# A change to a kernel

A Trainium2 kernel in raw Bass. Each change is traced through the code before it is run; then its result is given, and at the end why.

## The inputs

From the reference program:

~~~python
D_MODEL = 1024
BATCH = 1
SEQ = 256
DEPTH = 2
HEAD_DIM = 64
N_HEADS_DIFF = 4
N_HEADS_FOX = 4
N_HEADS_SB = 4
N_HEADS_DSA = 4
N_IDX_HEADS = 8
IDX_DIM = 64
TOPK_MAX = 256
ROPE_THETA = 500000.0
ROPE_DIM = HEAD_DIM // 4
Q_BLOCK = 128
D_FF = 2816
N_BRANCH = 4
NORM_EPS = 1e-6
SUBLN_EPS = 1e-5
W_DIFF = N_HEADS_DIFF * 2 * HEAD_DIM
W_FOX = N_HEADS_FOX * HEAD_DIM
W_SB = N_HEADS_SB * HEAD_DIM
W_DSA = N_HEADS_DSA * HEAD_DIM
IN_SPLITS = (
    W_DIFF, W_DIFF, W_DIFF,
    W_FOX, W_FOX, W_FOX, N_HEADS_FOX,
    W_SB, W_SB, W_SB,
    W_DSA, W_DSA, W_DSA, N_IDX_HEADS * IDX_DIM, IDX_DIM, N_IDX_HEADS,
)
IN_WIDTH = sum(IN_SPLITS)
DEPTH_2 = 1
CTX_LEN = 256
GRID_W = 64
H_A = 4
DK_A = 128
DV_A = 128
C_A = H_A * DV_A
SHORT_CONV = 5
CHUNK = 64
H_B = 8
N_B = 64
C_B = H_B * N_B
LORA_W = 64
LORA_A = 64
LORA_G = 128
A_COLS = 4 * C_A + 4 * H_A
B_COLS = 3 * C_B + 2 * LORA_W + 2 * LORA_A + LORA_G
IN_COLS = A_COLS + B_COLS + 2 * D_MODEL
N_GROUPS = 4
TOP_K = 2
def setup_inputs(seed=0):
    out = dict(first_inputs(seed))
    for name, value in second_inputs(seed + 1).items():
        if name != "x":
            out[name + "_2"] = value
    return out
def setup_inputs(seed=0):
    import zlib
    import numpy as np
    out = dict(_drawn_inputs(seed))
    spreads = {}
    factors = {'ffn1_norm': 3.379,
     'mix_norm': 2.924,
     'lam_q2': 7.79,
     'lam_k2': 3.192,
     'diff_gain': 5.582,
     'b_gate': 8.0,
     'ffn2_norm': 4.225,
     'ada_b_2': 5.162,
     'norm_mix_g_2': 3.646,
     'gdn_a_log_2': 3.123,
     'gdn_onorm_g_2': 7.61,
     'rwkv_w2_2': 6.528,
     'rwkv_a0_2': 8.0,
     'rwkv_k_k_2': 35.024,
     'rwkv_k_a_2': 4.048,
     'rwkv_lnx_g_2': 64.0,
     'rwkv_lnx_b_2': 64.0,
     'router_grp_b_2': 200.0,
     'router_exp_b_2': 56.832,
     'c_ctx_2': 4.399,
     'norm_ffn_g_2': 8.0,
     'router_grp_2': 4.484,
     'router_exp_2': 4.494,
     'moe_w_gate_2': 4.345,
     'moe_w_up_2': 4.003,
     'moe_w_down_2': 4.021}
    for name, (base, spread) in spreads.items():
        noise = np.random.default_rng([zlib.crc32(name.encode()), seed]).standard_normal(out[name].shape)
        drawn = base * np.exp(spread * noise) if base else spread * noise
        out[name] = __import__('jax').numpy.asarray(drawn.astype(out[name].dtype))
    for name, factor in factors.items():
        out[name] = (out[name] * factor).astype(out[name].dtype)
    return out
~~~

## The kernel

This version passes the check below. Parts that the changes do not touch are left out, as marked.

~~~python
import math
from contextlib import ExitStack
import numpy as np
import concourse.bass as bass
from concourse import mybir
F32 = mybir.dt.float32
F32R = mybir.dt.float32r
I32 = mybir.dt.int32
ALU = mybir.AluOpType
ACT = mybir.ActivationFunctionType
AXX = mybir.AxisListType.X
T = 256
DM = 1024
KD = 8
FF = 2816
NFF = 22
NEG = -1.0e30
# ... lines 18 to 24 stand in the diff
C_IND = 2560
C_NUM = 2562
C_I64, C_P64, C_Q64, C_L64 = 2690, 2754, 3010, 3138
C_SEL = 3906
NC = 3908
def constants():
    j = np.arange(128)[:, None]
    t = np.arange(128)[None, :]
    one = np.ones((128, 128))
    out = np.zeros((128, NC), np.float32)
    def put(at, *mats):
# ... lines 36 to 42 stand in the diff
    same = j // 64 == t // 64
    put(C_RW, -DECAY * same * ((j < t) - 0.5), -DECAY * same * ((j <= t) - 0.5),
        -DECAY * same * ((j > t) - 0.5), -DECAY * same * ((j >= t) - 0.5))
    j64, t64 = j % 64, t[:, 0:64]
    put(C_I64, j64 == t64)
    put(C_P64, j64 < t64, j64 <= t64, j64 > t64, j64 >= t64)
    put(C_Q64, j64 >= t64, j64 <= t64)
# ... lines 50 to 70 left out
class Counts:
# ... lines 72 to 79 left out
    def did(self, name, *key, by=1):
        count = SHARED.get(name, name)
        self.n[count] = self.n.get(count, 0) + by
        self.value[(name, *key)] = self.n[count]
        return self.sem(name), by
    def at(self, name, *key):
        return self.sem(name), self.known[(name, *key)] if self.known else 1
# ... lines 87 to 91 left out
    def wait_ge(self, sem, value):
        if self.seen.get(id(sem), 0) < value:
            self.engine.wait_ge(sem, value)
            self.seen[id(sem)] = value
NL = 2
NSLOT = 3
# ... lines 98 to 108 left out
ISV = {n for n, _, _ in V_SEGS}
# ... lines 110 to 114 left out
ROWS3 = [("ada_b_2", 48), ("c_2", 8), ("c_ctx_2", 8)]
A_Z, A_AB, B_0, G_0 = 1536, 2048, 2064, 3984
R_F1, R_MX, R_F2, R_FN, R_BG, R_DG = 0, 16, 32, 48, 56, 120
# ... lines 118 to 123 stand in the diff
def attention_order():
    order, count = [], {"gate": 0, "third": 0, "run": 0}
    last = dict(a=3, b=3, c=3, d=3, score=16, normalise=2)
    def gates(n):
        for _ in range(n):
# ... lines 129 to 172 left out
def program(nc, A, out, known):
    stack = ExitStack()
    with stack:
        counts = Counts(nc, stack, known)
        did, at, upto = counts.did, counts.at, counts.upto
        PE, DV, AC, PO, SP = (Queue(x) for x in (nc.tensor, nc.vector, nc.scalar, nc.gpsimd, nc.sync))
        V, S, P, M = nc.vector, nc.scalar, nc.gpsimd, nc.tensor
        def sb(name, col, shape, dt=F32):
            return nc.alloc_sbuf_tensor_at(name, [128, *shape], dt, offset=BASE + 4 * col)[:]
        CST = sb("CST", O_CST, [NC])
# ... lines 183 to 186 left out
        SM = sb("SM", O_SM, [1300])
# ... lines 188 to 203 left out
        def ps_of(*product):
            return PS[bank_of[product]]
# ... lines 206 to 220 left out
        def mm(o, lhsT, rhs, start, stop):
            return M.matmul(o, lhsT, rhs, start=start, stop=stop, skip_group_check=True)
# ... lines 223 to 229 left out
        def everyone(*marks):
            for x in (PE, DV, AC, PO):
                for mark in marks:
                    x.wait_ge(*at(*mark))
        jobs, job_no, ring_jobs = [], {}, [0]
        def job(key, fill, free, slot=None):
# ... lines 236 to 241 left out
            def f(slot):
                v = slot.rearrange("p (k g n) -> p k g n", k=KD, g=2)
                return [(v[:, :, 0, :], rows(w)[:, :, c:c + 256]),
                        (v[:, :, 1, :], rows(w)[:, :, FF + c:FF + c + 256])]
            return f
        def fill_k(w, k0, nk, c0, nc_):
            def f(slot):
                v = slot[:, 0:nk * nc_].rearrange("p (k n) -> p k n", k=nk)
                return [(v, rows(w)[:, k0:k0 + nk, c0:c0 + nc_])]
            return f
        def fill_by_row(w, nk, c0, nc_):
            def f(slot):
                v = slot[:, 0:nk * nc_].rearrange("p (k n) -> p k n", k=nk)
                return [(v[:, k], rows(w)[:, k, c0:c0 + nc_]) for k in range(nk)]
            return f
        def fill_two(l):
            def f(slot):
                v = slot.rearrange("p (b n) -> p b n", b=2)
                return [(v[:, i, :].rearrange("p (k n) -> p k n", k=2), rows(A[n][l]))
# ... lines 261 to 279 stand in the diff
        def jobs_ffn(f, wgu, wd):
            for j in range(11):
                job(("gu", f, j), fill_gu(wgu, 256 * j), ("low", f"f{f}", 2 * j + (1 if f else 2)))
                i = ada_at(f, 2 * j)
                if i is not None:
                    job(("ada", i), fill_k(A["ada_w_2"][0], 0, KD, 512 * i, 512), ("ada", i))
            for g in range(2):
                for i, (k0, nk) in enumerate(((0, 8), (8, 8), (16, 6))):
# ... lines 288 to 310 left out
        for u in range(2):
            job(("mgate", 0, u), fill_k(w2in, 0, KD, G_0 + 512 * u, 512), ("mgate", 0, 4 * u + 3))
            if u == 0:
                job(("o", 0), fill_k(A["w_o_a_2"][0], 0, 4, 0, DM), ("merge", 0, 7))
        one_by_one_from = len(jobs)
        for u in range(2):
            job(("mgate", 1, u), fill_by_row(w2in, KD, G_0 + 1024 + 512 * u, 512), ("mgate", 1, 4 * u + 3))
        job(("o", 1), fill_by_row(A["w_o_b_2"][0], 4, 0, DM), ("merge", 1, 7))
        one_by_one_to = len(jobs)
        for u in range(2):
            job(("out2", u), fill_k(A["w_out_2"][0], 0, KD, 512 * u, 512), ("out2", 4 * u + 3))
# ... lines 322 to 339 stand in the diff
                else:
                    for mark in opened.get(slot, ()):
                        SP.wait_ge(*at(*mark))
                holder[slot] = j
                for i, (dst, src) in enumerate(fill(slots[slot])):
                    if i and one_by_one_from <= j < one_by_one_to:
                        SP.wait_ge(*at(f"ring{slot}", j, i - 1))
                    nc.sync.dma_start(dst, src).then_inc(*did(f"ring{slot}", j, i, by=16))
                did(f"ring{slot}", j, by=0)
                sent[0] += 1
        class Stream:
# ... lines 351 to 353 left out
            def pair(self, h):
                _, (_, k, n, _, _) = self.halves[h]
# ... lines 356 to 374 left out
        class Split:
# ... lines 376 to 385 left out
            def first(self, part):
                PE.wait_ge(*at("low", self.name, part))
# ... lines 388 to 405 left out
        ANG = SM[:, 80:96].rearrange("p (t d) -> p t d", t=2)
# ... lines 407 to 410 left out
        RR = SM[:, 128:144].rearrange("p (t d) -> p t d", t=2)
        OWN_IN, IN_16, IN_32, OWN = SM[:, 32:48], SM[:, 48:56], SM[:, 56:60], SM[:, 64:80]
        ROWS = [ROWS1, ROWS2, ROWS3]
        n_rows = [sum(n for _, n in table) for table in ROWS]
        def row_loads(v):
            r = 0
            for name, n in ROWS[v]:
                ap = A[name]
                names = "abcd"[:len(ap.shape)]
                yield VR[v][r:r + n, :], ap.rearrange(f"{' '.join(names)} -> ({' '.join(names)})").rearrange(
                    "(r c) -> r c", c=128)
# ... lines 422 to 434 stand in the diff
            for i, n in enumerate(("lam_q1", "lam_k1", "lam_q2", "lam_k2")):
                load(LAMR[0:1, 2 * i:2 * i + 2, :], A[n].rearrange("(o l) d -> o l d", o=1))
            nc.sync.dma_start(POSI, A["positions"].rearrange("(t p) -> p t", p=128),
                              allow_slow_non_contiguous=True).then_inc(*did("late", by=16))
            load(BF, A["b_fgt"].rearrange("l h -> (l h)").partition_broadcast(128))
            load(RTW[:, :, 0:4], rows(A["router_grp_2"][0]))
            load(RTW[:, :, 4:36], rows(A["router_exp_2"][0]))
            load(RTB[:, 0:4], A["router_grp_b_2"][0].partition_broadcast(128))
            load(RTB[:, 4:36], A["router_exp_b_2"][0].partition_broadcast(128))
            load(DTB, A["gdn_dt_bias_2"][0].rearrange("d h -> (d h)").partition_broadcast(128))
            load(ALOG, A["gdn_a_log_2"][0].rearrange("d h -> (d h)").partition_broadcast(128))
        def turn(product, readers, src, among=every_bank):
# ... lines 447 to 451 left out
        def enter_pe():
            PE.wait_ge(*upto("first"))
# ... lines 454 to 508 left out
        def angle_dve(part):
# ... lines 510 to 518 left out
            for j, shift in ((part, 0.25 * part),):
# ... lines 520 to 528 left out
                src = ANG
                for cc in (c1, c2, c3):
# ... lines 531 to 533 left out
                    src = RR
# ... lines 535 to 543 left out
        def root_act(st, n, scale, eps, dst):
            AC.wait_ge(*at("sum", st))
            AC.wait_ge(*at("eps"))
            S.activation(dst, ps_of("sum", st)[:, 0:n], ACT.Sqrt, bias=eps, scale=scale).then_inc(*did("root", st))
        def root_dve(st, dst):
            DV.wait_ge(*at("root", st))
            V.reciprocal(dst, dst).then_inc(*did("rstd", st))
        class Head:
# ... lines 552 to 564 left out
            def square(self, k0, n):
                for k in range(k0, k0 + n):
                    S.activation(HA[:, k, :], XT[:, k, :], ACT.Square).then_inc(*did("squared", self.st, k))
# ... lines 568 to 593 left out
        def ffn(f, ws, head, then):
# ... lines 595 to 599 left out
            def tensor():
                for n in range(NFF):
                    parts = [ws.weights(n)] if n + f else []
# ... lines 603 to 730 left out
            def gpsimd():
                PO.wait_ge(*at("up", f, 0))
                if f == 3:
                    P.dma_start(HB.rearrange("p k n -> p (k n)").rearrange("p (t n) -> p t n", t=2), A["ctx_2"][0].rearrange(
                        "(t p) n -> p t n", p=128)).then_inc(*did("ctx", by=16))
# ... lines 736 to 761 left out
        def project(l, PQK, VN, TMP, forget, ws, head):
            SPB, FX, FA, FE, _ = forget
# ... lines 764 to 868 left out
        def attend(l, PQK, SG, VN, YT, ST, forget):
            ar = sb(f"AT{l}", STAGE + 13312, [13824])
            QKT = view(ar, 0, 25, T)
            EB, PTB = view(ar, 6400, 8, 384), view(ar, 9472, 8, 384)
            DUP, TMP = view(ar, 12544, 2, 128), view(ar, 12800, 1024)
            SPB, _, _, _, CQ = forget
# ... lines 875 to 877 left out
            SQ, R2 = QKT[:, 0:4, :], QKT[:, 4:8, :]
# ... lines 879 to 916 left out
            def third_pe(c):
# ... lines 918 to 923 left out
                ins.then_inc(*did("branch", l, 2, c))
            def third_dve(c):
                DV.wait_ge(*at("branch", l, 2, c))
                DV.wait_ge(*at("gated", l, 16 + c))
                V.tensor_tensor(HB[:, c, :], ps_of("branch", l, 2, c)[:, 0:T], SG[:, 16 + c, :], ALU.mult).then_inc(
                    *did("weighted", l, 2, c))
            def tensor():
# ... lines 931 to 942 left out
                mm(ps[:, 4:8], cst(C_TRI1), SPB[:, 1, :], False, True).then_inc(*did("cum", l))
                PE.wait_ge(*at("qk_a", l, 12))
                PE.wait_ge(*at("qk_v", l, 14))
                for kind, h, phase in order:
# ... lines 947 to 988 left out
                    elif kind in scored and phase == 2:
                        ps = bank(("turned", l, kind, h), ("probs", l, kind, h))
                        PE.wait_ge(*at("mixed", l, kind, h))
# ... lines 992 to 999 left out
                    elif kind == "c" and phase == 2:
# ... lines 1001 to 1005 left out
                        mm(ps[:, 256:384], cst(C_NGE), X[:, 256:384], True, True).then_inc(*did("after", l, h))
                    elif kind in "abcd" and phase == 3:
                        col, ne, rw, _ = v_of(kind, h)
# ... lines 1009 to 1013 left out
            def scalar():
# ... lines 1015 to 1021 left out
                for kind, h, phase in order:
# ... lines 1023 to 1031 left out
                    elif kind == "normalise" and phase == 0:
                        for h4 in range(4):
                            AC.wait_ge(*at("y", l, "a", h4))
                            S.activation(SQ[:, h4, :], YT[:, h4, :], ACT.Square).then_inc(*did("y_sq", l, h4))
# ... lines 1036 to 1064 left out
            def vector():
# ... lines 1066 to 1081 left out
                for kind, h, phase in order:
# ... lines 1083 to 1102 left out
                        V.tensor_tensor(Z, Z, ps_of("after", l, h)[:, 0:384], ALU.add).then_inc(*did("stuck_in", l, h))
                    elif kind in "abcd" and phase == 3:
                        _, _, rw, dst = v_of(kind, h)
                        DV.wait_ge(*at("weighed", l, kind, h))
                        V.tensor_copy(dst, ps_of("weighed", l, kind, h)[rw, 0:256]).then_inc(*did("y", l, kind, h))
            def soften(kind, h):
# ... lines 1109 to 1138 left out
                ins.then_inc(*(did("v") if kind == "a" else did("mixed", l, kind, h)))
                if kind == "a":
# ... lines 1141 to 1144 left out
                    ins.then_inc(*did("mixed", l, kind, h))
# ... lines 1146 to 1196 left out
        def branches(l, SG, YT, ws, then):
# ... lines 1198 to 1201 left out
            def tensor():
                for br, y0, nk in BEHIND:
# ... lines 1204 to 1208 left out
                    for c in range(KD):
# ... lines 1210 to 1220 left out
                        ins.then_inc(*did("branch", l, br, c))
# ... lines 1222 to 1246 left out
            def vector():
# ... lines 1248 to 1255 left out
                for i, (br, _, _) in enumerate(BEHIND):
                    for c in range(KD):
                        n = 8 * i + c
                        DV.wait_ge(*at("branch", l, br, c))
# ... lines 1260 to 1262 left out
                        V.tensor_tensor(tmp[:, n % 4, :], ps_of("branch", l, br, c)[:, 0:T], SG[:, 8 * br + c, :],
                                        ALU.mult).then_inc(*did("weighted", l, br, c))
# ... lines 1265 to 1296 left out
        def squares_act(st, src, sq):
            for c in range(0, KD, 2):
                S.activation(sq[:, c, :], src[:, c, :], ACT.Square).then_inc(*did("squared", st, c))
        def squares_dve(st, src, sq):
            for c in range(1, KD, 2):
                V.tensor_tensor(sq[:, c, :], src[:, c, :], src[:, c, :], ALU.mult).then_inc(*did("squared_v", st, c))
# ... lines 1303 to 1308 left out
        LAT = (0, 1)
# ... lines 1310 to 1316 left out
        class LastHead:
# ... lines 1318 to 1320 left out
            def act(self, k0, n):
                AC.wait_ge(*at("up", 3, NFF - 1))
                for c in range(k0, k0 + n, 2):
                    AC.wait_ge(*at("added", 3, c))
                    S.activation(self.xs[:, c, :], XT[:, c, :], ACT.Square).then_inc(*did("squared", "n0", c))
                    S.activation(self.xg[:, c, :], XT[:, c, :], ACT.Square, scale=vec(R_FN + c)).then_inc(
# ... lines 1327 to 1534 left out
        def gdn(area):
            QT, KT, KP, VP = area(0, 4, T), area(1024, 4, 2 * T), area(3072, 8, 2, 128), area(5120, 8, 2, 128)
            ZN, OA = area(7168, 4, 256), area(8192, 4, 256)
            PAD = [area(U0 + 520 * i, 520).rearrange("p (s n) -> p s n", s=2) for i in range(3)]
# ... lines 1539 to 1678 left out
            def conv_dve():
                for n in range(12):
# ... lines 1681 to 1704 left out
                    if n < 12:
# ... lines 1706 to 1711 left out
                        for tap in range(5):
                            wv = vec(R_CV + 12 * tap + 4 * i + j)
                            src = PAD[n % 3][:, 0:ns, tap:tap + T]
# ... lines 1715 to 1729 left out
            def conv_pool():
# ... lines 1731 to 1733 left out
                P.dma_start(ONG, A["gdn_onorm_g_2"][0].partition_broadcast(128)).then_inc(*did("onorm", by=16))
# ... lines 1735 to 1805 left out
            def gates_dve():
                dst = G64.rearrange("p i (s o) (e c) -> p e o i s c", o=2, e=2)
                for q in range(2):
                    src = ps_of("re_gate", q)[:, 0:64].rearrange("p (i s o e c) -> p e o i s c", i=2, s=4, o=2, e=2)
# ... lines 1810 to 2082 left out
            def tail_act(x):
# ... lines 2084 to 2086 left out
                if x == 6:
                    AC.wait_ge(*at("o_square"))
                    S.activation(SS, SS, ACT.Sqrt, bias=EPS[:, 0:1], scale=1.0 / 128).then_inc(*did("o_root"))
# ... lines 2090 to 2098 left out
            SS = SM[:, 1236:1244]
            o8 = OA.rearrange("p k (c n) -> p (k c) n", c=2)
            q8 = OSQ.rearrange("p k (c n) -> p (k c) n", c=2)
            def squares():
# ... lines 2103 to 2105 left out
                V.tensor_reduce(SS, q8, AXX, ALU.add).then_inc(*did("o_square"))
            def gated():
                DV.wait_ge(*at("o_root"))
                V.reciprocal(SS, SS).then_inc(*did("v"))
                DV.wait_ge(*upto("v"))
                V.tensor_tensor(o8, o8, SS.unsqueeze(2).broadcast_to([128, 8, 128]), ALU.mult).then_inc(*did("v"))
# ... lines 2112 to 2118 left out
        def rwkv_order():
# ... lines 2120 to 2125 left out
            def fill(*pieces):
                return [(piece,) for piece in pieces]
# ... lines 2128 to 2156 left out
        def rwkv(area, tail_pe, tail_act, tail_dve):
# ... lines 2158 to 2166 left out
            PAD = [area(10496 + 516 * i, 516).rearrange("p (s n) -> p s n", s=2) for i in (1, 2, 0)]
# ... lines 2168 to 2217 left out
            def shift_act():
                AC.wait_ge(*at("shift_zero", 2))
                for n in range(15):
# ... lines 2221 to 2226 left out
                    if 5 <= n < 9:
# ... lines 2228 to 2231 left out
                        S.activation(KKS[:, kj % 2, :], KKT[:, kj, :], ACT.Square).then_inc(*did("squared", "kk", kj))
# ... lines 2233 to 2297 left out
            def shift_pool():
# ... lines 2299 to 2304 left out
                for dst, src in ((EARLY[0], A["rwkv_w2_2"][0].rearrange("d r c -> (d r) c")),
# ... lines 2306 to 2308 left out
                    P.dma_start(dst, src).then_inc(*did("low_rank", by=16))
# ... lines 2310 to 2363 left out
            def pairs_pe(what, i, x):
# ... lines 2365 to 2373 left out
                elif what == "gate0":
                    sv = slot_of("mgate", 0, i // 4).rearrange("p (k n) -> p k n", k=KD)
                    if x == 0:
                        PE.wait_ge(*landed("mgate", 0, i // 4))
# ... lines 2378 to 2381 left out
                    if x:
                        ins.then_inc(*did("mgate", 0, i))
# ... lines 2384 to 2515 left out
            def gate1_pe(c, banks):
                sv = slot_of("mgate", 1, c // 4).rearrange("p (k n) -> p k n", k=KD)
                PE.wait_ge(*landed("mgate", 1, c // 4))
# ... lines 2519 to 2521 left out
                ins.then_inc(*did("mgate", 1, c))
            def gate1_act(c):
                AC.wait_ge(*at("mgate", 1, c))
                S.activation(SG1[c], ps_of("mgate", 1, c)[:, 0:T], ACT.Sigmoid).then_inc(*did("mgated", 1, c))
            def scan_act():
                for what, i, x in (piece for together in order for piece in together):
# ... lines 2528 to 2533 left out
                    elif what == "gate0" and x:
                        AC.wait_ge(*at("mgate", 0, i))
                        if i > 1:
                            AC.wait_ge(*at("weighed_b", 0, i - 2))
                        S.activation(SGB[i % 2], ps_of("mgate", 0, i)[:, 0:T], ACT.Sigmoid).then_inc(*did("mgated", 0, i))
# ... lines 2539 to 2604 left out
            def scan_dve():
                for what, i, x in (piece for together in order for piece in together):
# ... lines 2607 to 2665 left out
                    elif what == "out" and u.lat:
                        y = YA[:, u.k[x], :, :]
                        src = ps_of("rw_out", i, x)[:, 0:256].rearrange("p (c n) -> p c n", c=4)
                        DV.wait_ge(*at("rw_out", i, x))
                        if u.other is None:
                            DV.wait_ge(*at("weighed_b", 0, 7))
                            V.tensor_copy(y, src).then_inc(*did("ya", i, x))
                        else:
                            DV.wait_ge(*at("ya", u.other, 1))
                            V.tensor_tensor(y, y, src, ALU.add).then_inc(*did("ya", i, x))
# ... lines 2676 to 2713 left out
        def merge(area, Y0, SG1, gate1_pe, gate1_act):
# ... lines 2715 to 2725 left out
            def tensor():
# ... lines 2727 to 2743 left out
                for t in LAT:
# ... lines 2745 to 2749 left out
                    ins.then_inc(*did("glo", t))
# ... lines 2751 to 2767 left out
                for c in range(KD):
# ... lines 2769 to 2771 left out
                    for k in range(KD):
                        PE.wait_ge(*at("summed", k))
# ... lines 2774 to 2791 left out
            def vector():
# ... lines 2793 to 2830 left out
                for t in LAT:
                    DV.wait_ge(*at("glo", t))
                    V.tensor_tensor(YA[:, 2 * t:2 * t + 2, :], YA[:, 2 * t:2 * t + 2, :], ps_of("glo", t).rearrange(
                        "p (k n) -> p k n", k=2), ALU.mult).then_inc(*did("ya_gated", t))
# ... lines 2835 to 2841 left out
                for c in range(KD):
# ... lines 2843 to 2846 left out
                    V.tensor_tensor(Y0[c], Y0[c], SG1[c], ALU.add).then_inc(*did("summed", c))
# ... lines 2848 to 2851 left out
            def gpsimd():
                PO.wait_ge(*at("kt", 7))
                PO.wait_ge(*at("bon_in", 7))
                for dst, src in ((LG, A["rwkv_lnx_g_2"][0]), (LB, A["rwkv_lnx_b_2"][0])):
                    for p, (own, _) in enumerate(HALVES):
                        for c in range(4):
                            P.dma_start(dst[own, 64 * c:64 * c + 64], src[128 * c + 64 * p:128 * c + 64 * p + 64].partition_broadcast(
                                64)).then_inc(*did("lnx", by=16))
            route = Route()
# ... lines 2861 to 2864 left out
            return route
        def moe_jobs(branch):
            del jobs[first_expert:]
            ring_jobs[0] = ring_at_experts
# ... lines 2869 to 2874 stand in the diff
                    jobs.append(out2_last)
                slot = expert_slots[i % len(expert_slots)]
                if kind == "e":
                    job(("e", 4 * n + x), fill_e(4 * n + x), ("eg", n) if branch == "g" else ("dg", 4 * n + x), slot)
                else:
                    job(("d", n, x), fill_d(n, x),
                        ("dd", n, x) if branch == "d" else ("y", n, 1), slot)
        M5 = cst(C_NGE, 1024)
        class Route:
# ... lines 2884 to 2904 left out
            def pe(self, c):
# ... lines 2906 to 2922 left out
                if c == KD - 1:
                    ins.then_inc(*did("route"))
            def act(self):
                S.activation(self.ms, EPS, ACT.Sqrt).then_inc(*did("spread_root"))
                for c in range(KD):
                    AC.wait_ge(*at("mixed2", c))
                    S.activation(self.XS[:, c, :], XT[:, c, :], ACT.Square).then_inc(*did("squared", "n3", c))
                AC.wait_ge(*at("route"))
# ... lines 2931 to 2940 left out
            def rows_pe(self, c):
                for t in LAT:
                    ps = bank(("acc", t, c // 4), among=(4, 5, 6, 7))
                    for j in range(4):
                        ins = mm(ps[:, 128 * j:128 * j + 128], XT[:, c + j, 128 * t:128 * t + 128], ident, j == 0, False)
                ins.then_inc(*did("acc", c))
            def places_pe(self):
                self.m5_pe()
                self.rows_pe(0)
                ps = bank(("ranks",), ("rank",), among=(0, 1, 2))
                one = self.px.rearrange("p t g e -> p t (g e)")
                PE.wait_ge(*at("picked"))
                mm(ps[:, 64:96], ones, one[:, 0], True, False)
                mm(ps[:, 64:96], ones, one[:, 1], False, True)
# ... lines 2955 to 2961 stand in the diff
                    for t in LAT:
                        AC.wait_ge(*at("turned", "u", t, c))
                        S.activation(self.UT[:, t].rearrange("p k q -> p q k")[:, 16 * c:16 * c + 64, :],
                                     ps_of("turned", "u", t, c).rearrange("p (q k) -> p q k", k=KD), ACT.Identity,
                                     scale=self.rs[:, t:t + 1]).then_inc(*did("u_rows", t, c))
                for o in range(2):
                    AC.wait_ge(*at("m5_rows", o))
                    S.activation(M5[:, 512 * o:512 * o + 512], ps_of("m5_rows", o), ACT.Copy).then_inc(*did("m5", o))
# ... lines 2970 to 2972 left out
                S.activation(self.xg, self.xg, ACT.Exp).then_inc(*did("expert_exp"))
            def places_dve(self):
# ... lines 2975 to 2980 left out
                def chosen(t, n0, n1):
# ... lines 2982 to 2991 left out
                    V.scalar_tensor_tensor(out=LO[:, t, :], in0=ps_of("route")[:, 36 * t:36 * t + 36],
                                           scalar=self.rs[:, t:t + 1], in1=RTB, op0=ALU.mult, op1=ALU.add).then_inc(
                        *did("logits", t))
# ... lines 2995 to 3041 left out
                for t in LAT:
                    chosen(t, 0, 1).then_inc(*did("chosen", t, 0))
                DV.wait_ge(*upto("v"))
                V.tensor_copy(self.FLAG, flag[:, 1:2]).then_inc(*did("known"))
                for t in LAT:
                    chosen(t, 1, 2).then_inc(*did("chosen", t, 1))
                for t in LAT:
                    chosen(t, 2, 8).then_inc(*did("chosen", t, 2))
                DV.wait_ge(*at("expert_exp"))
# ... lines 3051 to 3065 left out
        def experts(route):
# ... lines 3067 to 3087 left out
            with nc.Else():
                load_ring(len(jobs))
                dense(route)
        def gathered(route):
            ar = sb("AR4", STAGE + 25856, [3200])
            XG = [view(ar, 1024 * i, KD, 128) for i in range(2)]
            S1 = [view(ar, 2176 + 256 * i, 256) for i in range(2)]
            HT = [view(ar, 2688 + 256 * i, 2, 128) for i in range(2)]
            SQ = [view(ar, 1024 * i, 512) for i in range(2)]
            BACK, Y = [CST[:, C_RW + 256 * i:C_RW + 256 * i + 256] for i in range(2)], CST[:, 2754:3778]
            rows_ = XT.rearrange("p k n -> p (k n)")
# ... lines 3099 to 3105 stand in the diff
                def gather(n):
                    for t in LAT:
                        PE.wait_ge(*at("chosen", t, min(n, 2)))
                    for half in range(2):
                        ps = bank(("xm", n, half), ("xm_out", n, 4 * half + 3), among=work)
                        for k in range(4 * half, 4 * half + 4):
                            for t in LAT:
# ... lines 3113 to 3117 left out
                def up(n):
                    ps = bank(("up", n), ("h_scaled", n), among=work)
                    for k in range(KD):
                        PE.wait_ge(*at("xm_out", n, k))
                        for c in range(4):
# ... lines 3123 to 3128 stand in the diff
                def turned(n):
                    PE.wait_ge(*at("h_scaled", n))
                    turn(("turned", "h", n), [("h_out", n)], [
                        S1[n % 2].rearrange("p (q h) -> p h q", h=2)[:, h, :] if n < 7 else S1[n % 2][:, 128 * h:128 * h + 128]
                        for h in range(2)], among=work)
                def down(n):
                    ps = [bank(("y", n, o), ("y_out", n, o), among=work) for o in range(2)]
# ... lines 3136 to 3153 left out
                                ins.then_inc(*did("y", n, o))
                def spread(n):
                    PE.wait_ge(*at("back", n))
# ... lines 3157 to 3163 stand in the diff
                    if n < 7:
# ... lines 3165 to 3170 stand in the diff
                    for t in LAT:
                        ins = mm(ps[:, 4 * n:4 * n + 4], CHOSEN[:, t, n], cmb[:, t, n // 2, 4 * (n % 2):4 * (n % 2) + 4],
                                 t == 0, t == 1)
# ... lines 3174 to 3187 left out
            def scalar():
                def places(n):
                    for k in range(KD):
                        AC.wait_ge(*at("xm", n, k // 4))
                        if n > 1 and k == 0:
                            AC.wait_ge(*at("eg", n - 2))
                        S.activation(XG[n % 2][:, k, :], ps_of("xm", n, k // 4)[:, 128 * (k % 4):128 * (k % 4) + 128],
# ... lines 3195 to 3203 stand in the diff
                        AC.wait_ge(*at("turned", "h", n - 2))
                    S.activation(S1[n % 2], ps_of("up", n)[:, 0:256], ACT.Silu).then_inc(*did("h_silu", n))
                    if 0 < n < 7:
                        places(n + 1)
# ... lines 3208 to 3210 left out
                    S.activation(BACK[n % 2], ps_of("turned", "back", n)[:, 0:T], ACT.Copy).then_inc(*did("back", n))
                    if n == 0:
                        places(1)
                AC.wait_ge(*at("h_silu", 7))
                S.activation(SS[:, 0, 2:4], EPS, ACT.Sqrt).then_inc(*did("end_root"))
                AC.wait_ge(*at("end_root"))
# ... lines 3217 to 3223 stand in the diff
                        *did("root", "end", t))
                AC.wait_ge(*at("rstd", "end", 1))
                AC.wait_ge(*at("g_out"))
                S.activation(YO[:, 1, 0:512], YO[:, 1, 0:512], ACT.Identity, scale=SS[:, 1, 3:4]).then_inc(*did("out_a", 1, 0))
                for c in range(2):
                    AC.wait_ge(*at("out_a", 1, 0) if c == 0 else at("out_v", 1, 1))
                    cols = slice(512 * c, 512 * c + 512)
                    S.dma_start(out[0, 128:256, cols], YO[:, 1, cols]).then_inc(*did("stored", 1, c, by=16))
            def vector():
# ... lines 3233 to 3238 left out
                for n in range(8):
# ... lines 3240 to 3247 left out
                    for o in range(2):
                        DV.wait_ge(*at("y", n, o))
                        DV.wait_ge(*at("m5", o))
                        if n:
                            DV.wait_ge(*at("spread", n - 1))
                        V.tensor_tensor(Y[:, 512 * o:512 * o + 512], ps_of("y", n, o), M5[:, 512 * o:512 * o + 512],
                                        ALU.mult).then_inc(*did("y_out", n, o))
                DV.wait_ge(*upto("g_row"))
                for t in LAT:
                    for o in range(2):
# ... lines 3258 to 3264 stand in the diff
                    for o in range(2):
# ... lines 3266 to 3272 stand in the diff
            vector()
            for o in range(2):
                SP.wait_ge(*at("out_v", 0, o))
                cols = slice(512 * o, 512 * o + 512)
                nc.sync.dma_start(out[0, 0:128, cols], YO[:, 0, cols]).then_inc(*did("stored", 0, o, by=16))
            SP.wait_ge(*upto("stored"))
        def dense(route):
            ar = sb("AR5", STAGE + 25856, [3200])
# ... lines 3281 to 3285 left out
            work, kept = (0, 1, 2, 3), (4, 5, 6, 7)
            order = [(n, c, i) for n in range(8) for c in range(4) for i in range(2)]
            def tensor():
# ... lines 3289 to 3292 left out
                PE.wait_ge(*at("combined"))
# ... lines 3294 to 3300 left out
                for n in range(8):
# ... lines 3302 to 3316 left out
                    for x in range(2):
# ... lines 3318 to 3325 left out
                        ins.then_inc(*did("dd", n, x))
# ... lines 3327 to 3342 left out
            def vector():
                DV.wait_ge(*at("turned", "cmb"))
                V.tensor_copy(cbT[0:32, :], ps_of("turned", "cmb")[0:32, 0:T]).then_inc(*did("cb_t"))
                for j, (n, c, i) in enumerate(order):
# ... lines 3347 to 3351 left out
                    if n:
                        DV.wait_ge(*at("dd", n - 1, 1))
                    V.tensor_tensor(HD[:, c, i, :], S1[:, j % 2, :], ps_of("wide_c", 4 * n + c)[:, 0:T], ALU.mult).then_inc(
                        *did("c_scaled", n, c, i))
                DV.wait_ge(*at("dd", 7, 1))
                for c in range(KD):
                    V.scalar_tensor_tensor(out=XT[:, c, :], in0=ps_of("all_y", c // 2)[:, T * (c % 2):T * (c % 2) + T],
# ... lines 3359 to 3365 stand in the diff
            end.store()
        class Finish:
            def __init__(self, YO, tag):
                self.st, self.YO, self.ms, self.rs = "end_" + tag, YO, RST[:, 0:2], RST[:, 2:4]
# ... lines 3370 to 3387 left out
            def act(self):
                st = self.st
                S.activation(self.ms, EPS, ACT.Sqrt).then_inc(*did("root", st, 0))
                for c in range(KD):
# ... lines 3392 to 3394 left out
                    S.activation(HB[:, c, :], XT[:, c, :], ACT.Square).then_inc(*did("squared", st, c))
# ... lines 3396 to 3413 left out
            def store(self):
                for c in (0, 4):
                    for t in range(2):
                        SP.wait_ge(*at("out_v" if t else "out_a", self.st, t, c))
                        cols = slice(128 * c, 128 * c + 512)
                        nc.sync.dma_start(out[0, 128 * t:128 * t + 128, cols], self.YO[:, t, cols]).then_inc(
                            *did("stored", self.st, t, c, by=16))
                SP.wait_ge(*upto("stored"))
# ... lines 3422 to 3424 left out
        SP.wait_ge(*upto("first"))
# ... lines 3426 to 3444 left out
        for layer in range(NL):
            first, second = 2 * layer, 2 * layer + 1
# ... lines 3447 to 3472 left out
def kernel(**inputs):
    import concourse.bacc as _bacc
    from concourse.bass_utils import run_bass_kernel_spmd as _run
    arrays = {f"in_{name}": np.ascontiguousarray(inputs[name]) for name in _INS}
# ... lines 3477 to 3483 stand in the diff
        known = program(nc, args, o, known)
    r = _run(nc, [arrays], core_ids=[0])
    return r.results[0]["out_0"]
~~~

## The check

Each version is built for the chip and then run in the instruction-level simulator with its race detector on. The run must end, and the outputs must be finite and agree with the reference within bounds. A version can fail by a data race, a semaphore race, a deadlock, NaN or inf, wrong values, a read of memory that it has not written, or a refusal by the build. The simulator fills memory that was never written with NaN and refuses most reads of bytes that still belong to an earlier tile.

## Change 1, to the kernel above

~~~diff
--- before.py
+++ after.py
@@ -18,7 +18,7 @@
 GONE = -3.0e38
 TWO_PI = 2.0 * math.pi
 DECAY = math.exp(-0.5)
-C_ID, C_ONE, C_TRI1, C_NGE, C_NONE = 0, 128, 256, 512, 640
+C_TRI1, C_ID, C_ONE, C_NGE, C_NONE = 0, 256, 384, 512, 640
 C_CAUS, C_SBM = 768, 1152
 C_PAIR = 1536
 C_RW = 2048
@@ -36,7 +36,7 @@
         for m in mats:
             out[:, at:at + m.shape[1]] = m
             at += m.shape[1]
-    put(C_ID, j == t, one, j <= t, one, -1.0 * (j >= t), -one)
+    put(C_TRI1, j <= t, one, j == t, one, -1.0 * (j >= t), -one)
     put(C_CAUS, NEG * (t > j), 0 * one, NEG * (t > j))
     put(C_SBM, NEG * (j >= t), 0 * one, NEG * (j >= t))
     put(C_PAIR, j < t, j <= t, j > t, j >= t)
@@ -118,6 +118,8 @@
 ROWS1 = [("ffn1_norm", 16), ("mix_norm", 16), ("ffn2_norm", 16), ("final_norm", 8), ("b_gate", 64),
          ("diff_gain", 2)]
 BASE = 16512
+SCRATCH = 1024
+O_SPARE = (SCRATCH - 16384) // 4
 O_CST, O_RB, O_XT, O_H, O_VEC, O_SM = 0, 3912, 16200, 18248, 22344, 22728
 STAGE = 24024
 X_HIGH, X_LOW, W_HIGH, W_LOW = (STAGE + x for x in (12800, 14848, 16896, 23040))
@@ -261,19 +263,21 @@
                         for i, n in enumerate(("w_br_b", "w_br_c"))]
             return f
         def fill_e(e):
-            def f(slot):
+            def f(slot, half=None):
                 v = slot.rearrange("p (s n) -> p s n", s=2)
-                return [(v[:, s, :], A[n][0, e // 8, e % 8].rearrange("(p k) n -> p (k n)", k=KD))
+                part = slice(0, 2048) if half is None else slice(1024 * half, 1024 * half + 1024)
+                return [(v[:, s, part], A[n][0, e // 8, e % 8].rearrange("(p k) n -> p (k n)", k=KD)[:, part])
                         for s, n in ((0, "moe_w_gate_2"), (1, "moe_w_up_2"))]
             return f
         def fill_d(n, x):
-            def f(slot):
+            def f(slot, half=None):
                 if n == 7:
                     return [(slot.rearrange("p (e n) -> p e n", e=4), A["moe_w_down_2"][
                         0, 3, 4:8, 128 * x:128 * x + 128, :].rearrange("e p n -> p e n"))]
                 e = 4 * (n % 2) + 2 * x
-                return [(slot.rearrange("p (e n) -> p e n", e=2), A["moe_w_down_2"][0, n // 2, e:e + 2].rearrange(
-                    "e (p h) n -> p e (h n)", h=2))]
+                part = slice(0, 2048) if half is None else slice(1024 * half, 1024 * half + 1024)
+                return [(slot.rearrange("p (e n) -> p e n", e=2)[:, :, part], A["moe_w_down_2"][0, n // 2, e:e + 2].rearrange(
+                    "e (p h) n -> p e (h n)", h=2)[:, :, part])]
             return f
         def ada_at(f, n):
             return 3 * f + n // 6 - 1 if n in (6, 12, 18) else None
@@ -322,18 +326,33 @@
         first_expert, ring_at_experts = len(jobs) - 1, ring_jobs[0]
         out2_last = jobs.pop()
         slots = [RB[:, i, :] for i in range(NSLOT)] + [sb(f"EX{i}", STAGE + c, [4096]) for i, c in enumerate(
-            (13568, 17664, 21760, 9472, 4736))] + [sb("EX5", O_H, [4096])]
+            (13568, 17664, 21760, 9472, 4736))] + [sb("EX5", O_H, [4096]), sb("EX6", O_SPARE, [4096])]
         opened = {3: [("rw_out", 7, 1)], 4: [("rw_out", 7, 1)], 5: [("rw_out", 7, 1)], 6: [("turned", "ya", 1)],
-                  7: [("summed", 7)], 8: [("mgate", 1, 7), ("glo", 1)]}
-        expert_slots = (3, 4, 5, 8, 6, ring_jobs[0] % NSLOT, (ring_jobs[0] + 1) % NSLOT, (ring_jobs[0] + 2) % NSLOT, 7)
+                  7: [("summed", 7)], 8: [("mgate", 1, 7), ("glo", 1)], 9: [("mixed", 1, "b", 3)]}
+        expert_slots = (9, 3, 4, 5, 8, 6, ring_jobs[0] % NSLOT, (ring_jobs[0] + 1) % NSLOT, (ring_jobs[0] + 2) % NSLOT, 7)
         def slot_of(*key):
             return slots[jobs[job_no[key]][2]]
         def landed(*key):
             return at(f"ring{jobs[job_no[key]][2]}", job_no[key])
-        sent, holder = [0], {}
+        sent, holder, in_halves = [0], {}, [None, None]
+        def load_halves(first, last):
+            for half in range(2):
+                for j in range(first, last):
+                    fill, _, slot = jobs[j]
+                    SP.wait_ge(*at("eg_half" if half == 0 else "eg", 0))
+                    holder[slot] = j
+                    parts = fill(slots[slot], half)
+                    for i, (dst, src) in enumerate(parts):
+                        nc.sync.dma_start(dst, src).then_inc(*did(f"ring{slot}", j, len(parts) * half + i, by=16))
+                    if half:
+                        did(f"ring{slot}", j, by=0)
+            sent[0] = last
         def load_ring(upto_job):
             while sent[0] < upto_job:
                 j = sent[0]
+                if j == in_halves[0]:
+                    load_halves(*in_halves)
+                    continue
                 fill, free, slot = jobs[j]
                 if slot in holder:
                     SP.wait_ge(*at(*jobs[holder[slot]][1]))
@@ -422,13 +441,14 @@
                 r += n
         def first_loads():
             nc.scalar.dma_start(XN, A["x"][0].rearrange("(t p) n -> p t n", p=128)).then_inc(*did("first", by=16))
-            nc.scalar.dma_start(CST[:, 0:256], A["consts"][:, 0:256]).then_inc(*did("first", by=16))
+            nc.scalar.dma_start(CST[:, 256:512], A["consts"][:, 256:512]).then_inc(*did("first", by=16))
             for dst, src in row_loads(0):
                 nc.scalar.dma_start(dst, src).then_inc(*did("first", by=16))
         def late_loads():
             def load(dst, src):
                 nc.sync.dma_start(dst, src).then_inc(*did("late", by=16))
-            load(CST[:, 256:NC], A["consts"][:, 256:NC])
+            load(CST[:, 0:256], A["consts"][:, 0:256])
+            load(CST[:, 512:NC], A["consts"][:, 512:NC])
             for v in (1, 2):
                 for dst, src in row_loads(v):
                     load(dst, src)
@@ -2869,6 +2889,8 @@
             of_experts = [(kind, n, x) for n in range(8) for kind, x in
                           (("e", 0), ("e", 1), ("e", 2), ("e", 3), ("d", 0), ("d", 1))]
             of_experts[40:46] = of_experts[42:46] + of_experts[40:42]
+            at_halves = len(jobs) + 1 + len(expert_slots)
+            in_halves[:] = [at_halves, at_halves + 4] if branch == "g" else [None, None]
             for i, (kind, n, x) in enumerate(of_experts):
                 if i == 3:
                     job_no[("out2", 1)] = len(jobs)
@@ -2955,7 +2977,6 @@
                 mm(ps[:, 0:32], cst(C_PAIR), one[:, 0], True, True)
                 mm(ps[:, 32:64], ones, one[:, 0], True, False)
                 mm(ps[:, 32:64], cst(C_PAIR), one[:, 1], False, True).then_inc(*did("ranks"))
-                self.rows_pe(4)
             def places_act(self):
                 AC.wait_ge(*at("rstd_x"))
                 for c in (0, 4):
@@ -3099,7 +3120,9 @@
             GR = rows_[:, 1024:2048]
             UT, CHOSEN, cmb, CW, CWC, SS = route.UT, route.CHOSEN, route.cmb, route.CW, route.CWC, route.SS
             YO = route.UT.rearrange("p t k q -> p t (k q)")
-            work, accs = (0, 1, 2, 3), [ps_of("acc", t, o) for t in LAT for o in range(2)]
+            work = (0, 1, 2, 3)
+            def acc(t, o):
+                return ps_of("acc", t, o)
             def up_of(e):
                 return slot_of("e", e).rearrange("p (s k n) -> p s k n", s=2, k=KD)
             def tensor():
@@ -3123,6 +3146,8 @@
                             PE.wait_ge(*landed("e", 4 * n + c))
                             ins = mm(ps[32 * c:32 * c + 32, :].rearrange("p (s n) -> p s n", s=2),
                                      XG[n % 2][:, k, 32 * c:32 * c + 32], up_of(4 * n + c)[:, :, k, :], k == 0, k == KD - 1)
+                        if n == 0 and k == KD // 2 - 1:
+                            ins.then_inc(*did("eg_half", n))
                     ins.then_inc(*did("eg", n))
                 def back(n):
                     turn(("turned", "back", n), [("back", n)], [CHOSEN[:, t, n] for t in LAT], among=work)
@@ -3157,7 +3182,7 @@
                     for t in LAT:
                         for o in range(2):
                             PE.wait_ge(*at("y_out", n, o))
-                            ins = mm(accs[2 * t + o], BACK[n % 2][:, 128 * t:128 * t + 128], Y[:, 512 * o:512 * o + 512],
+                            ins = mm(acc(t, o), BACK[n % 2][:, 128 * t:128 * t + 128], Y[:, 512 * o:512 * o + 512],
                                      False, n == 7)
                             if n == 7:
                                 ins.then_inc(*did("moe_sum", t, o))
@@ -3165,6 +3190,7 @@
                         ins.then_inc(*did("spread", n))
                 gather(0)
                 up(0)
+                route.rows_pe(4)
                 PE.wait_ge(*at("combined"))
                 ps = bank(("cw",), ("cw_in",), among=work)
                 for n in range(8):
@@ -3195,9 +3221,9 @@
                                      ACT.Identity, bias=PV[:, k, 1:2], scale=PV[:, k, 0:1]).then_inc(*did("xm_out", n, k))
                 PV = OWN.rearrange("p (k s) -> p k s", s=2)
                 AC.wait_ge(*at("owned"))
+                places(0)
                 AC.wait_ge(*at("acc", 4))
                 S.dma_start(GR, A["final_norm_g_2"].partition_broadcast(128)).then_inc(*did("g_row", by=16))
-                places(0)
                 for n in range(8):
                     AC.wait_ge(*at("eg", n))
                     if n > 1:
@@ -3217,7 +3243,7 @@
                 for t in LAT:
                     for o in range(2):
                         AC.wait_ge(*at("moe_sum", t, o))
-                        S.activation(SQ[o], accs[2 * t + o], ACT.Square, accum_out=SS[:, t, o:o + 1]).then_inc(
+                        S.activation(SQ[o], acc(t, o), ACT.Square, accum_out=SS[:, t, o:o + 1]).then_inc(
                             *did("squared", "end", t, o))
                     AC.wait_ge(*at("sums", t))
                     S.activation(SS[:, t, 2:3], SS[:, t, 2:3], ACT.Sqrt, bias=EPS[:, 0:1], scale=1.0 / DM).then_inc(
@@ -3258,7 +3284,7 @@
                         DV.wait_ge(*at("squared", "end", t, o))
                     V.tensor_tensor(SS[:, t, 2:3], SS[:, t, 0:1], SS[:, t, 1:2], ALU.add).then_inc(*did("sums", t))
                     if t:
-                        V.tensor_tensor(YO[:, 1, 0:512], accs[2], GR[:, 0:512], ALU.mult).then_inc(*did("g_out"))
+                        V.tensor_tensor(YO[:, 1, 0:512], acc(1, 0), GR[:, 0:512], ALU.mult).then_inc(*did("g_out"))
                     DV.wait_ge(*at("root", "end", t))
                     V.reciprocal(SS[:, t, 3:4], SS[:, t, 2:3]).then_inc(*did("rstd", "end", t))
                     DV.wait_ge(*at("rstd", "end", t))
@@ -3266,7 +3292,7 @@
                         if t and o == 0:
                             continue
                         cols = slice(512 * o, 512 * o + 512)
-                        V.scalar_tensor_tensor(out=YO[:, t, cols], in0=accs[2 * t + o], scalar=SS[:, t, 3:4], in1=GR[:, cols],
+                        V.scalar_tensor_tensor(out=YO[:, t, cols], in0=acc(t, o), scalar=SS[:, t, 3:4], in1=GR[:, cols],
                                                op0=ALU.mult, op1=ALU.mult).then_inc(*did("out_v", t, o))
             tensor()
             scalar()
@@ -3359,7 +3385,7 @@
                                            scalar=MOD[:, 40 + c, 0:1], in1=XT[:, c, :], op0=ALU.mult,
                                            op1=ALU.add).then_inc(*did("moe_in", c))
                 end.dve()
-            everyone(("acc", 4), ("m5", 1), ("expert_exp",), ("combined",), ("chosen", 1, 2))
+            everyone(("acc", 0), ("m5", 1), ("expert_exp",), ("combined",), ("chosen", 1, 2))
             tensor()
             scalar()
             vector()
@@ -3477,7 +3503,7 @@
     arrays["in_consts"] = constants()
     known = None
     for _ in range(2):
-        nc = _bacc.Bacc("TRN2", target_bir_lowering=False, num_devices=1)
+        nc = _bacc.Bacc("TRN2", target_bir_lowering=False, num_devices=1, dynamic_dma_scratch_size=SCRATCH)
         args = {name[3:]: nc.dram_tensor(name, a.shape, mybir.dt.from_np(a.dtype), kind="ExternalInput").ap()
                 for name, a in arrays.items()}
         o = nc.dram_tensor("out_0", (1, T, DM), F32, kind="ExternalOutput").ap()
~~~

### Trace

1. The hunks in order.
- Constants: `C_TRI1` moves to columns 0:256, `C_ID`/`C_ONE` to 256:512; `put` is reordered.
- `SCRATCH = 1024`, `O_SPARE`: a new SBUF address.
- `fill_e`, `fill_d`: optional half.
- `slots` gains EX6 (index 9), `opened[9]`, `expert_slots` has ten entries, `load_halves` and `in_halves` are new.
- First and late constant loads are resplit (sems `first`, `late`).
- `at_halves` in `moe_jobs`.
- `rows_pe(4)` leaves `places_pe` and enters `gathered` after `up(0)`; `accs` becomes `acc(t, o)`.
- Semaphore `eg_half`.
- ACT: `places(0)` now precedes the `acc` 4 wait.
- Dense `everyone` waits `acc` 0.
- `Bacc(..., dynamic_dma_scratch_size=SCRATCH)`.

2. Constants. The new order `j <= t, one, j == t, one, -(j >= t), -one` puts the matrices at 0, 128, 256, 384, 512, 640. `C_TRI1=0`, `C_ID=256`, `C_ONE=384`, `C_NGE=512`, `C_NONE=640` all match. Triangle-then-ones and identity-then-ones stay contiguous. A wide slice running from ones into the triangle, or one from `C_TRI1` wider than 256 columns, would change meaning, and no printed line takes one. `M5 = cst(C_NGE, 1024)` spans 512:1536, untouched.

3. Loads. `first` brings 256:512, exactly identity and ones, which were the 0:256 of the old layout. The triangle was in `late` before (old 256:NC) and is in `late` now. 0:256, 256:512 and 512:NC cover all 3908 columns. The additional `late` DMA is counted by `did`.

4. EX6 address. `O_SPARE = (1024-16384)/4 = -3840`; the offset is 16512 - 15360 = 1152 bytes. Its 16384 bytes end at 17536, while CST begins at 16512. The overlap is 1024 bytes, CST columns 0:256. Does anyone read those afterwards? They hold only `C_TRI1`. The printed reader is `cum` in `attend`, before the head loop of each layer. `opened[9]` is `("mixed", 1, "b", 3)`, a late phase of layer 1, whose forget-bias data descends from `cum`. SP also reaches this job only after the earlier ring jobs, whose slots were freed by merge-stage PE work. Identity, used by `rows_pe(4)`, starts at byte 17536, just past EX6. Any reader of `C_TRI1` in the omitted gdn or route lines cannot be seen.

5. Bottom end. The old BASE is 16384 + 128; the new start is 1024 + 128 = 1152, leaving the same 128-byte gap behind the scratch. Can Pool DMAs live in a 1 KiB scratch? The Trainium skill warns that too many descriptors for the Pool carveout hang. With 16-byte descriptors, 1024 bytes in a partition hold 64. The `ctx` load has 128 x 2 rows of 4096 bytes, or 16 data descriptors per engine plus one for completion. The `onorm` broadcast has 8 plus one. The `lnx` pieces have 64 rows, 4 plus one each. Each single DMA fits. Whether the builder has a larger minimum, and how a ring wraps over sixteen `lnx` pieces, is not printed.

6. Job indices. After `del jobs[first_expert:]`, call the length F. Items i<3 sit at F+i; `out2_last` enters at F+3; items i>=3 sit at F+1+i. `at_halves = F+1+10` is item 10. Items 10..13 are d(1,0), d(1,1), e8, e9 in slots 9, 3, 4, 5. Their former holders are items 0..3, e0..e3 in slots 9, 3, 4, 5. All four are released by `eg` 0, so the range is right. `fill_d` with n=1 skips the n==7 path, which ignores `half`.

7. Halves. An expert slot is (s=2, k=8, n=256), so k 0..3 are columns 0:1024 of each s. `part` for half 0 is 0:1024 in both fills; the down slot is (e=2, 2048), with identical byte halves. The down source `(h n)` splits at h, 1024 each, and destination and source shapes are [128,2,1024]. `eg_half` rides on the c=3 matmul at k=3. Matmuls complete in program order per the Trainium skill's tensor-engine page, so all sixteen reads of half 0 are done. PE continues with columns 1024:2048 while DMA writes 0:1024: disjoint bytes. Half 1 waits `eg` 0.

8. Ring counts. For d(1,0) each half adds 16, total 32; for e8 each half adds 32, total 64. `did(f"ring{slot}", j, by=0)` runs only after half 1, so `landed` means the full total. Could an earlier `landed` wait be met by these increments? PE passed `landed` for e0..e3 at k=0, before `eg_half` fires. Two DMAs in flight share ring9, yet its waiter asks for the complete total, so no intermediate value is trusted.

9. Does a slot wait form a cycle? Item m waits for item m-10. e(n,0) and e(n,1) follow e(n-2,2) and e(n-2,3); e(n,2) and e(n,3) follow d(n-2,0) and d(n-2,1), freed by `("y", n-2, 1)`; d(n,x) follows e(n-1,x), freed by `eg` n-1. First trips: item 14, e(2,2), takes slot 8 after y(0). y(0) needs items 4, 5, and `up(1)` needs items 6..9, all ahead in the queue. Middle: item 20, e(3,2), waits y(1). Last: swapped items 40..43 are e(7,x) behind e(5,x); 44, 45 are d(6,x) behind d(5,x); 46, 47 are d(7,x) behind e(6,0), e(6,1). None needs a later item if `up(n+1)` precedes or follows `down(n)`; the exact PE loop is partly omitted. Dense uses `dg`/`dd` with the same distances, and `in_halves` is None there.

10. Moved `rows_pe(4)`. PE: gather(0), up(0), rows_pe(4), then combined. up(0) waits `xm_out` from ACT `places(0)`. Had ACT still waited `acc` 4 first, a cycle would exist; the hunk puts `places(0)` first, which breaks it. The GR DMA overwrites XT k 4..7, exactly what `rows_pe(4)` reads, and stays behind `AC.wait_ge(*at("acc", 4))`. ACT's next wait is `eg` 0, already past on PE.

11. Accumulators. `bank(("acc", t, 1), among=(4,5,6,7))` now runs after work confined to banks 0..3; `bank` itself is omitted. Its first matmul has start at j==0, clearing the bank before any spread. `spread` comes later with start False. `accs` was evaluated at entry and would lack (t,1); `acc(t, o)` resolves during or after `tensor()`, which is traced first. `acc(1, 0)` equals old `accs[2]`.

12. Dense. No `acc` 4 is made on that path, and `everyone(("acc", 0), ...)` asks for the one made before the branch. Keeping `acc` 4 would have hung. PE overwrites the acc 0 banks in its own order; `m5`, `combined` and `chosen` still guard the rest.

13. Weighing. No printed line gives a fault. The riskiest access is EX6 over CST 0:256, closed by the constant reorder and `opened[9]`; next is the half refill, closed by `eg_half` at k=3. The residual risk is the 1 KiB scratch and hidden readers of `C_TRI1`, or a hidden wait on `acc` 4. The forecast is a pass.

Verdict before the run: it passes the check (chance of passing: 80 in 100).

### Result

The version failed with a semaphore race.

~~~text
SemaphoreRace: PE (I-24845) waits for semaphore $112 s_ring9 >= 48, which can be met by SP (I-24558) (incremented it to 48) and also by SP (I-24565) (incremented it to 64): on hardware the wait may pass after either.
~~~

## Trying a fix

The message says that PE waits for `s_ring9` at 48, while SP raises it to 48 and then to 64. Job e0 leaves slot 9 at 32, by two DMAs. The halves of d(1,0) are one DMA each, so the gathered branch ends that job at 64 and should wait there. The dense branch loads the same job whole: 32 + 16 = 48. Both branches record it under one key, `("ring9", j)`, and `at` reads `known` from the first pass. Likely, since the branch code is left out, counts are restored before the dense branch and its 48 overwrites 64. The line that sets this off is `in_halves[:] = ... if branch == "g" else [None, None]`. Slots 3, 4 and 5, and all later jobs there, have the same slip. A repair has to give both branches equal ring counts. Splitting dense loads too, behind the dense marks, does so without touching left-out users of the keys.

~~~diff
--- before.py
+++ after.py
@@ -337,8 +337,10 @@
         sent, holder, in_halves = [0], {}, [None, None]
         def load_halves(first, last):
+            marks = [jobs[holder[jobs[j][2]]][1] for j in range(first, last)]
             for half in range(2):
                 for j in range(first, last):
                     fill, _, slot = jobs[j]
-                    SP.wait_ge(*at("eg_half" if half == 0 else "eg", 0))
+                    mark = marks[j - first]
+                    SP.wait_ge(*(at("eg_half", 0) if half == 0 and mark[0] == "eg" else at(*mark)))
                     holder[slot] = j
                     parts = fill(slots[slot], half)
@@ -2891,5 +2893,5 @@
             of_experts[40:46] = of_experts[42:46] + of_experts[40:42]
             at_halves = len(jobs) + 1 + len(expert_slots)
-            in_halves[:] = [at_halves, at_halves + 4] if branch == "g" else [None, None]
+            in_halves[:] = [at_halves, at_halves + 4]
             for i, (kind, n, x) in enumerate(of_experts):
                 if i == 3:
~~~

Each branch now records 64 for d(1,0) on ring 9, and equal totals for the other three split jobs and all later jobs, so every `landed` wait asks for the full count. Gathered keeps `eg_half` and `eg` 0. Dense waits for `dg` 0 to 3, which need only jobs already sent, so no cycle appears. The risks are left-out restoring of `holder` and counts, and a second fault, such as the 1 KiB scratch or the moved `rows_pe(4)`, hidden so far. Chance of passing: 80 in 100.

The patched version passed the check.

The pass confirms that equal ring counts in both branches remove the race; it tested no hunk alone, and the patched version was not run on a chip. This is a cure, and the gathered split stays. In dense, half 1 of d(1,0) now follows the wait for `dg` 3. "A repair has to give both branches equal ring counts" is too strong: keys that name the branch would also do. That counts are restored before dense was a guess at left-out lines; the 48 in the message fits it.

## Why change 1 failed

Among DMA increments on one semaphore, one that a wait did not count is safe only if it is ordered after the wait, or after the increments that the wait counted. In the gathered branch, the wait for 48 counts one half of d(1,0). The other half's increment is ordered after neither: SP issues half 1 after `eg` 0, without waiting for half 0 to land or for PE's wait to pass. Before the change, both branches filled each job with the same number of DMAs, so one stored value served both. A chip could be harmed too (not run): the first half's count does not cover half 1, and the Trainium skill's DMA page says that with two in-flight DMAs on one semaphore a wait can pass before the data has landed.

The trace in hindsight. Step 8 went wrong. It counted only the gathered branch ("total 32; for e8 each half adds 32, total 64") and concluded "so `landed` means the full total". It assumed that the number waited for comes from the branch that waits.

Step 9 even recorded that "`in_halves` is None there" for dense, but drew no count from it. Tabulating both branches shows the gap: e8 in slot 4 ends at 96 gathered against 64 dense, and the later e(3,2) on `ring9` at 96 against 80. `known = program(nc, args, o, known)` hands on one value per key, so at least one branch had to wait for the wrong number.

Step 8's remark that no intermediate value is trusted is false for the same reason. Step 13's "No printed line gives a fault" falls with it: the shared key and the unequal DMA counts are printed, and its list of residual risks leaves them out. Steps 7, 10 and 11 stand.

To carry over. When a change alters the increments of a semaphore in only one of two branches, by splitting a transfer or otherwise, and wait values come from a table keyed without the branch, recount every increment per key in both branches and compare them with the single stored value.
